# A change to a kernel

A Trainium2 kernel in raw Bass. Each change is traced through the code before it is run; then its result is given, and at the end why.

## The inputs

From the reference program:

~~~python
D_MODEL = 2048
BATCH = 1
SEQ = 512
DEPTH = 1
DEC_BATCH = 8
DEC_SEQ = 4
PAST_LEN = 2048
PAGE_SIZE = 128
MIX_WIDTH = D_MODEL
MLA_WIDTH = MIX_WIDTH // 2
CMLP_WIDTH = MIX_WIDTH - MLA_WIDTH
V_HEAD = 128
MLA_HEADS = MLA_WIDTH // V_HEAD
QK_NOPE = 128
QK_ROPE = 64
Q_RANK = 512
KV_RANK = 256
CHUNK = 128
CMLP_GW = 128
CMLP_GROUPS = CMLP_WIDTH // CMLP_GW
D_IN = Q_RANK + KV_RANK + QK_ROPE + 2 * CMLP_WIDTH
MEM_LEN = 256
MEM_HEADS = 4
MEM_HD = 128
MEM_INNER = MEM_HEADS * MEM_HD
D_FF = 4 * D_MODEL
Q_BLOCK = 128
ROPE_THETA = 10000.0
EPS = 1e-6
MLA_SCALE = (QK_NOPE + QK_ROPE) ** -0.5
kernel_name = 'hymba_mla_chunkmlp_decoder_step'
~~~

The reference program's inputs, by name, type and shape:

~~~text
x_prompt: float32 [1, 512, 2048]
x_sample: float32 [8, 4, 2048]
cache_kv_latent: float32 [1, 160, 128, 256]
cache_k_rope: float32 [1, 160, 128, 64]
cache_mem_k: float32 [1, 8, 256, 4, 128]
cache_mem_v: float32 [1, 8, 256, 4, 128]
page_table: int32 [8, 16]
mem_prompt: float32 [1, 256, 2048]
norm_mix_g: float32 [1, 2048]
w_in: float32 [1, 2048, 2880]
q_norm_g: float32 [1, 512]
w_q_up: float32 [1, 512, 1536]
kv_norm_g: float32 [1, 256]
w_uk: float32 [1, 256, 8, 128]
w_uv: float32 [1, 256, 8, 128]
v_norm_g: float32 [1, 1024]
w_spatial: float32 [1, 8, 128, 128]
b_spatial: float32 [1, 8, 128]
attn_out_g: float32 [1, 1024]
cmlp_out_g: float32 [1, 1024]
w_out: float32 [1, 2048, 2048]
norm_mem_g: float32 [1, 2048]
mem_in_g: float32 [1, 2048]
w_mem_q: float32 [1, 2048, 512]
w_mem_k: float32 [1, 2048, 512]
w_mem_v: float32 [1, 2048, 512]
w_mem_o: float32 [1, 512, 2048]
norm_ffn_g: float32 [1, 2048]
w_ffn_up: float32 [1, 2048, 8192]
w_ffn_down: float32 [1, 8192, 2048]
final_norm_g: float32 [2048]
~~~

## The kernel

This version passes the check below. Parts that the changes do not touch are left out, as marked.

~~~python
from contextlib import ExitStack
import concourse.bass as bass
from concourse import mybir
F32 = mybir.dt.float32
F32R = mybir.dt.float32r
I32 = mybir.dt.int32
ALU = mybir.AluOpType
ACT = mybir.ActivationFunctionType
AX = mybir.AxisListType.X
P = 128
D = 2048
KD = D // P
NP, NB, TS = 512, 8, 4
NS = NB * TS
TOK = NP + NS
HALF = TOK // 2
HEADS, ROPE, RT = 8, 64, 2
# ... lines 18 to 22 left out
UP_PAIRS, UP_UNITS, UP_TERMS = 32, 128, 7
DOWN_PAIRS, DOWN_OUTS, DOWN_UNITS = 32, 8, 128
FULL, SEVEN = 2, 30
EPS = 1e-6
MLA_SCALE = float((128 + ROPE) ** -0.5)
# ... lines 28 to 31 left out
U_QUP, U_KV, U_OUT, U_MEMQ, U_MEMO, U_FFN = 62, 68, 72, 104, 112, 120
U_SEVEN, U_DOWN = U_FFN + 4 * FULL, U_FFN + UP_UNITS
UNITS = U_FFN + UP_UNITS + DOWN_UNITS
DOWN_ROUNDS = DOWN_PAIRS + DOWN_OUTS - 1
ROUND_PAIRS = [range(max(0, r - DOWN_OUTS + 1), min(DOWN_PAIRS - 1, r) + 1) for r in range(DOWN_ROUNDS)]
ITEMS = [(r, p) for r in range(DOWN_ROUNDS) for p in ROUND_PAIRS[r]]
ROUND_OUT = [r % DOWN_OUTS for r in range(DOWN_ROUNDS)]
# ... lines 39 to 54 stand in the diff
STAT_NO = {s: i for i, s in enumerate(STATS)}
SQ0, ADD0 = {}, {}
_sq = _ad = 0
for _s in STATS:
# ... lines 59 to 61 left out
GAINS = {}
_g = 0
for _s, _n in (("x", 16), ("q", 4), ("kv", 2), ("v", 8), ("a", 8), ("c", 8), ("x2", 16), ("m", 16), ("x3", 16),
               ("x4", 16)):
# ... lines 66 to 68 left out
C_ID, C_ONE, C_COS, C_SIN = 0, 128, 256, 256 + TOK
# ... lines 70 to 76 left out
class Chain:
    def __init__(self, eng, sem):
        self.eng, self.sem, self.n, self.loop = eng, sem, 0, None
# ... lines 80 to 83 left out
    def enter(self, i, per):
        self.base, self.per, self.n0 = self.n, per, self.n
        self.loop, self.n = i * per + self.base, 0
    def leave(self, trips):
# ... lines 88 to 94 stand in the diff
        at_end = [ARENA]
        def place(name, shape, dt, at):
            size = 4
            for s in shape[1:]:
                size *= s
            assert at % 32 == 0 and at + size <= 229344, (name, at, size)
            return nc.alloc_sbuf_tensor_at(name, shape, dt, offset=at)
# ... lines 102 to 108 left out
        def sem(name):
            return ctx.enter_context(nc.semaphore(name))
        RAW = fixed("raw", [P, 4, 8, 128])
        HL = [fixed(f"hl{s}", [P, 2, 8, 128], F32R) for s in range(2)]
        C = fixed("consts_sb", [P, N_CONST])
        G = fixed("gains_sb", [P, N_GAINS])
        ACCA = place("head_square_sum", [P, TOK], F32, ARENA + 13312)
        S_AT = at_end[0]
        RX = fixed("rstd_x", [P, TOK])
        TMP_AT = at_end[0]
        TMP = [fixed(f"square{s}", [P, TOK]) for s in range(2)]
        ACC_AT = at_end[0]
        ACC = fixed("square_sum", [P, TOK])
# ... lines 122 to 134 left out
        HM, HN, HS, HR = HM2[:, 0:4], HN2[:, 0:4], HS2[:, 0:4], HR2[:, 0:4]
# ... lines 136 to 152 left out
        EPSC = fixed("eps", [P, 1])
        WARM = fixed("table_loads", [P, len(STATS) + 1])
        PTAB = fixed("page_ids", [1, NB * PAGES], I32)
        TB = at_end[0]
        T = TOK * 4
        XG = place("xg", [P, 2, KD, TOK], F32R, TB)
        Z = place("z", [P, Z_TILES, TOK], F32, TB + 32 * T)
        X = place("x", [P, KD, TOK], F32, TB + 32 * T)
# ... lines 161 to 173 left out
        Q = place("q_heads", [P, 12, TOK], F32, TB + 60 * T)
        KK = place("k_heads", [P, HEADS, NP], F32, TB + 63552)
        VV = place("v_heads", [P, 4, 1024], F32, TB + 79936)
# ... lines 177 to 217 left out
        def x_raw(i, side, part):
            t0, t1 = ((0, 4), (1, 6))[side]
            if i == 5:
                return [(x_term(5, t0, part), slice(0, HALF)), (x_term(5, t1, part), slice(HALF, TOK))]
# ... lines 222 to 232 left out
        UW = place("up_units", [P, 6, 8, 128], F32, ARENA)
        HLU = [place("hl_sums", [P, 2, 8, 128], F32R, TB + 38 * T), HL[1]]
        HLA = [place(f"hl_blocks{s}", [P, 2, 6, 128], F32R, TB + 32 * T + 6144 * s) for s in range(2)]
        HO = place("hidden_out", [P, 2, TOK], F32, TMP_AT)
# ... lines 237 to 247 stand in the diff
            return HB[i][:, {0: 0, 6: 1, 1: 2}[term], part, :]
        CST = [place("down_out0", [P, 2, TOK], F32, TB + 46 * T),
# ... lines 250 to 257 stand in the diff
        PMK = [place("mem_probs_spread", [P, MH, SPREAD], F32, S_AT + 4608), QMK]
        MS = place("mem_sample_probs", [P, MEM], F32, TB + 133632)
        MOR = place("mem_sample_rows", [P, 128], F32, QAS_AT + 512)
        PSUM = ctx.enter_context(nc.psum_tensor("psum", [P, 8, 512], F32))
        ident, ones = C[:, C_ID:C_ID + 128], C[:, C_ONE:C_ONE + 128]
# ... lines 263 to 270 left out
        ld_w = [sem(f"loaded_unit_slot{s}") for s in range(4)]
        ld_kt = [sem(f"loaded_page_cols{q}") for q in range(4)]
        ld_nat = sem("loaded_page_rows")
        w_hi, w_lo, w_used = sem("unit_hi"), sem("unit_lo"), sem("unit_used")
# ... lines 275 to 277 left out
        sq, added, stat_sum, root, rstd = [sem(n) for n in "squared added squares_summed rooted rstd_ready".split()]
# ... lines 279 to 312 left out
        u_s1, u_s2, u_sum, u_hi, u_lo, u_sum_lo = [
            sem(n) for n in ("up_first_sum up_second_sums up_sums up_blocks_hi up_blocks_lo up_sums_lo").split()]
        u_term, u_copied, u_ev, u_relu, h_sq = [
            sem(n) for n in "up_terms_done up_terms_copied up_evacuated up_relu hidden_squared".split()]
# ... lines 317 to 334 stand in the diff
            def load_unit(n, s, after):
                sp.wait_ge(w_lo, after)
                sp.dma_start(RAW[:, s, :, :], w_stream[bass.ds(n, 1), :, :, :].rearrange("a p b n -> (a p) b n"))\
                    .then_inc(ld_w[s], 16)
            def load_units(first, n):
                with sp.Fori(0, n // 4) as i:
                    for s in range(4):
                        load_unit(i * 4 + (first + s), s, i * 4 + (first + s + 1))
# ... lines 343 to 345 left out
            sp.wait_ge(ld_pg, 16)
            sp.wait_ge(w_used, U_QUP + 1)
# ... lines 348 to 352 left out
            for b in range(NB):
                sp.wait_ge(kt_used, b + 1)
                for q in range(4):
                    if b == 0 and q == 2:
                        sp.wait_ge(w_lo, U_OUT + 2 + 4)
# ... lines 358 to 362 left out
            sp.wait_ge(kt_used, NB + 1)
            load_unit(U_OUT + 2, 2, U_OUT + 3)
            sp.wait_ge(s_cols, NB)
            sp.wait_ge(stat_sum, STAT_NO["a"] + 1)
            load_unit(U_OUT + 3, 3, U_OUT + 4)
            load_units(U_OUT + 4, U_MEMO + 4 - U_OUT - 4)
            sp.wait_ge(w_used, U_MEMO)
            sp.dma_start(CK[:, :, :, :], mem_k_t).then_inc(ld_ck, 16)
            sp.dma_start(CV[:, :, :, :], mem_v_p).then_inc(ld_cv, 16)
# ... lines 372 to 374 left out
            sp.wait_ge(t_out, G_MEMO + KD)
            sp.dma_start(x_keep, X[:, :, :]).then_inc(st_x, 16)
            for n in (U_FFN + 6, U_FFN + 7):
                load_unit(n, n % 4, n + 1)
            def load_up(j, u):
                sp.wait_ge(u_lo, j * 4 + (u + 1))
                sp.dma_start(UW[:, u, :, :], w_stream[bass.ds(j * 4 + (U_SEVEN + u), 1), :, :, :]
                             .rearrange("a p b n -> (a p) b n")).then_inc(ld_u[u], 16)
# ... lines 383 to 445 stand in the diff
            sp.wait_ge(st_y, 16 * KD // 2)
        @block.gpsimd
        def _(pool):
            pool.sem_inc(w_lo, 4)
            def unit_low(i, s):
                pool.wait_ge(w_hi, i * 4 + (s + 1))
                nc.gpsimd.tensor_tensor(HL[s % 2][:, 1, :, :], RAW[:, s, :, :], HL[s % 2][:, 0, :, :].bitcast(F32),
                                        ALU.subtract).then_inc(w_lo, 1)
# ... lines 454 to 459 left out
            pool.wait_ge(w_used, U_KV)
            with pool.Fori(0, NB) as b:
                _, rows_of = nc.values_load_multi_w_load_instructions(
                    PTAB[0:1, bass.ds(b * PAGES, PAGES)], engines=[mybir.EngineType.Pool], min_val=0,
                    max_val=pool_n.shape[0] - 1)
                pool.wait_ge(pvs, b + 1)
                for g in range(PAGES):
                    pool.dma_start(NAT[:, g, :], pool_n[bass.ds(rows_of[g], 1), :, :]
# ... lines 468 to 470 left out
            with pool.Fori(U_OUT // 4 + 1, U_SEVEN // 4) as i:
                for s in range(4):
                    unit_low(i, s)
            pool.wait_ge(st_x, 16)
            for r in range(DOWN_ROUNDS):
                if r in DIRECT:
# ... lines 477 to 484 stand in the diff
            act.dma_start(G[:, :], gains).then_inc(ld_g, 16)
            for c in range(4):
                act.dma_start(X[:, 4 * c:4 * c + 4, :], x_t[:, 4 * c:4 * c + 4, :]).then_inc(ld_x[c], 16)
            act.dma_start(C[:, :], consts).then_inc(ld_c, 16)
            act.dma_start(MR[:, :, :], mem_t).then_inc(ld_m, 16)
            act.dma_start(PTAB[:, :], pages).then_inc(ld_pg, 16)
# ... lines 491 to 493 left out
            def hi(n):
                act.wait_ge(ld_w[n % 4], 16 * (n // 4 + 1))
                if n >= 2:
                    act.wait_ge(w_used, n - 1)
                nc.scalar.copy(HL[n % 2][:, 0, :, :], RAW[:, n % 4, :, :]).then_inc(w_hi, 1)
            def hi_loop(i, k, first, per=4):
                n = first + k
                act.wait_ge(ld_w[n % 4], (i * (per // 4) + (n // 4 + 1)) * 16)
                act.wait_ge(w_used, i * per + (n - 1))
                nc.scalar.copy(HL[n % 2][:, 0, :, :], RAW[:, n % 4, :, :]).then_inc(w_hi, 1)
            def square(name, k, src, w=TOK):
                if k == 0:
                    no = STAT_NO[name]
                    if no:
                        act.wait_ge(stat_sum, no)
                    nc.scalar.activation(ACC[:, 0:w], src, ACT.Square).then_inc(sq, 1)
# ... lines 510 to 514 left out
                nc.scalar.activation(TMP[k % 2][:, 0:w], src, ACT.Square).then_inc(sq, 1)
            def sqrt(name, dst, bank, width, w, free):
                no = STAT_NO[name]
                nc.scalar.activation(WARM[:, no:no + 1], EPSC[:, :], ACT.Sqrt)
                act.wait_ge(stat_sum, STAT_NO[name] + 1)
                for s, v in free:
                    act.wait_ge(s, v)
                if w == TOK:
                    src = PSUM[:, bank:bank + 2, 0:HALF]
                    out = dst[:, :].rearrange("p (a n) -> p a n", a=2)
                else:
                    src, out = PSUM[:, bank, 0:w], dst[:, 0:w]
                nc.scalar.activation(out, src, ACT.Sqrt, bias=EPSC[:, 0:1], scale=1.0 / width).then_inc(root, 1)
# ... lines 528 to 530 left out
            for k in range(KD):
                act.wait_ge(ld_x[k // 4], 16)
                nc.scalar.activation(XG[:, 0, k, :], X[:, k, :], ACT.Copy, scale=G[:, k:k + 1]).then_inc(xg_hi, 1)
# ... lines 534 to 557 left out
            def squares(name, first, n, at):
                for k in range(first, first + n):
                    act.wait_ge(t_out, at + k + 1)
# ... lines 561 to 638 left out
            def head_exp(h):
                act.wait_ge(nb, h + 1)
                for qb in range(4):
                    n = (qb + 1) * 128
                    last = nc.scalar.activation(PR[:, P_AT[qb]:P_AT[qb] + n], PSUM[:, qb, 0:n], ACT.Exp,
                                                bias=HN[:, qb:qb + 1], scale=MLA_SCALE,
# ... lines 645 to 709 left out
            def split_hi(name, first):
                for k in range(KD):
                    act.wait_ge(w_used, first)
                    act.wait_ge(t_out, {"x2": G_MEMQ, "x3": G_FFN}[name])
                    nc.scalar.activation(XG[:, 0, k, :], X[:, k, :], ACT.Copy,
                                         scale=G[:, GAINS[name] + k:GAINS[name] + k + 1]).then_inc(xg_hi, 1)
# ... lines 716 to 748 left out
            no = len(STATS)
# ... lines 750 to 769 left out
            def x3_square(k):
# ... lines 771 to 773 left out
                dst = TMP[k % 2] if k else ACC
                nc.scalar.activation(dst[:, :], X[:, k, :], ACT.Square).then_inc(x3_sq, 1)
            def two(t):
                return t.rearrange("p (a n) -> p a n", a=2)
            def x_blocks_hi(k):
                act.wait_ge(t_out, G_MEMO + k + 1)
                if k >= 12:
                    act.wait_ge(w_used, U_FFN)
                g = G[:, GAINS["x3"] + k:GAINS["x3"] + k + 1]
                for dst, cols in x_raw(k // 2, k % 2, 0):
                    src = X[:, k, cols]
                    last = nc.scalar.activation(dst, two(src) if len(dst.shape) == 3 else src, ACT.Copy, scale=g)
                last.then_inc(x_hi, 1)
            def scaled_block(i):
                k = 2 * i
                return nc.scalar.activation(EV[2 + i % 2][:, :], X[:, k, HALF:TOK], ACT.Copy,
                                            scale=G[:, GAINS["x3"] + k:GAINS["x3"] + k + 1])
# ... lines 791 to 805 left out
            def x_last_hi(i):
                act.wait_ge(z_sum, i + 1)
                nc.scalar.copy(x_term(i, 4, 0), x_last_raw(i)).then_inc(z_hi, 1)
            def up_blocks_hi(j, r):
                act.wait_ge(ld_u[r % 4], (j + (r // 4 + 1)) * 16)
                act.wait_ge(w_used, j * 4 + (U_SEVEN + r - 1))
                nc.scalar.copy(HLA[r % 2][:, 0, :, :], UW[:, r % 4, 2:8, :]).then_inc(u_hi, 1)
            def up_sums_hi(j, r):
                s = r % 2
                act.wait_ge(u_sum, j * 4 + (r + 1))
                nc.scalar.copy(HLU[s][:, 0, :, :], UW[:, 4 + s, :, :]).then_inc(w_hi, 1)
            def hidden_square(j):
                act.wait_ge(u_relu, j * 2 + 2)
                nc.scalar.activation(HO[:, :, :], HO[:, :, :], ACT.Square).then_inc(h_sq, 1)
# ... lines 820 to 831 left out
            for v in range(8):
# ... lines 833 to 841 left out
                if v == 1:
                    sqrt("x3", RX, 0, D, TOK, [(t_out, G_MEMQ + 4)])
                if v == 4:
                    hidden_square(0)
                if v > 4:
                    act.wait_ge(w_used, U_FFN + v)
# ... lines 848 to 851 left out
            act.wait_ge(st_x, 16)
            up_blocks_hi(0, 0)
            up_sums_hi(0, 0)
            def up_copy(j, n):
                bank, dst, free = ((0, 0, 5), (2, 2, 7), (3, 3, 6), (4, 4, 7))[n]
# ... lines 857 to 877 stand in the diff
                if first:
                    act.wait_ge(w_used, U_SEVEN)
                    x_block_again(6)
                    x_block_again(7)
                    x_last_hi(6)
                    x_last_hi(7)
# ... lines 884 to 895 stand in the diff
                    form_hi(-1)
                for n in range(4):
                    up_copy(j, n)
            up_pair(0, True, False)
            with act.Fori(1, SEVEN - 1) as j:
                up_pair(j, False, False)
            up_pair(SEVEN - 1, False, True)
            def down_copies(r):
# ... lines 904 to 916 stand in the diff
                if q < DOWN_UNITS - 1:
                    up_blocks_hi(0, n + 1)
                for r in MID_ENDS:
                    if ROUND_END[r] // 2 == q:
                        down_copies(r)
                if q < DOWN_UNITS - 1:
                    up_sums_hi(0, n + 1)
                if q == 1:
                    hidden_square(UP_PAIRS - 1)
                form_hi(q)
                for r in range(DOWN_ROUNDS):
# ... lines 928 to 937 stand in the diff
            step = Chain(dve, vch)
            tt, ts, stt = nc.vector.tensor_tensor, nc.vector.tensor_scalar, nc.vector.scalar_tensor_tensor
            nc.vector.memset(EPSC[:, :], EPS).then_inc(eps_ok, 1)
# ... lines 941 to 943 left out
            dve.sem_inc(pt_lo, 1)
            dve.sem_inc(u_lo, 4)
            dve.sem_inc(u_ev, 7)
            dve.sem_inc(st_h, 16)
            dve.sem_inc(ol, 1)
            dve.sem_inc(h_out, 1)
            dve.wait_ge(ld_g, 16)
            def accumulate(name, w=TOK):
                for k in range(1, SQUARED[name]):
# ... lines 953 to 955 left out
                    tt(ACC[:, 0:w], ACC[:, 0:w], TMP[k % 2][:, 0:w], ALU.add).then_inc(added, 1)
            def split_lo(name, base):
                for k in range(KD):
                    dve.wait_ge(xg_hi, base + k + 1)
                    g = GAINS[name] + k
                    stt(XG[:, 1, k, :], X[:, k, :], G[:, g:g + 1], XG[:, 0, k, :].bitcast(F32), ALU.mult,
                        ALU.subtract).then_inc(xg_lo, 1)
            def invert(name, dst, w=TOK):
                dve.wait_ge(root, STAT_NO[name] + 1)
                nc.vector.reciprocal(dst[:, 0:w], dst[:, 0:w]).then_inc(rstd, 1)
                dve.wait_ge(rstd, STAT_NO[name] + 1)
# ... lines 967 to 971 left out
            def z_out(g):
                dve.wait_ge(w_used, 2 * (g + 1))
                tt(two(Z[:, g, :]), banks(g), two(RX[:, :]), ALU.mult).then_inc(t_out, 1)
# ... lines 975 to 997 left out
            def normed(name, k, at, done):
                g = GAINS[name] + k
                stt(Z[:, at + k, :], Z[:, at + k, :], G[:, g:g + 1], RB[:, :], ALU.mult, ALU.mult).then_inc(done, 1)
# ... lines 1001 to 1134 left out
            for h in range(HEADS):
                src = Q[ROPE * (h % 2):ROPE * (h % 2) + ROPE, 8 + h // 2, NP:TOK].rearrange("p (b t) -> p b t", b=NB)
# ... lines 1137 to 1153 left out
            def stage_v(h, link):
                src = VV[:, :, bass.ds(h * 128, 128)]
# ... lines 1156 to 1393 left out
            def x_blocks_lo(k):
                dve.wait_ge(x_hi, k + 1)
                g = G[:, GAINS["x3"] + k:GAINS["x3"] + k + 1]
                for (lo, cols), (hi_part, _) in zip(x_raw(k // 2, k % 2, 1), x_raw(k // 2, k % 2, 0)):
                    src = X[:, k, cols]
# ... lines 1399 to 1405 left out
            def x_sums_made(i):
# ... lines 1407 to 1412 left out
                stt(s2, b0, gb, s5, ALU.mult, ALU.subtract).then_inc(x_sum, 1)
# ... lines 1414 to 1418 left out
            def x_last_made(i):
                ga, gb, a0, a1, b0, b1 = scaled_parts(i)
                dve.wait_ge(z_ready, i + 1)
                dve.wait_ge(w_used, U_FFN + 5 + i // 2)
                stt(x_last_raw(i), b1, gb, a1, ALU.mult, ALU.subtract).then_inc(z_sum, 1)
            def x_last_lo(i):
                dve.wait_ge(z_hi, i + 1)
                tt(x_term(i, 4, 1), x_last_raw(i), x_term(i, 4, 0).bitcast(F32), ALU.subtract).then_inc(z_lo, 1)
            def full_pair_out(j):
                dve.wait_ge(w_used, U_FFN + 4 * j + 4)
                dve.wait_ge(st_h, 16 * j + 16)
# ... lines 1430 to 1433 left out
            def up_sums(j, r):
                s, at = r % 2, r % 4
                w, d = UW[:, at, :, :], UW[:, 4 + s, :, :]
                dve.wait_ge(ld_u[at], (j + (r // 4 + 1)) * 16)
                if r >= 2:
                    dve.wait_ge(u_sum_lo, j * 4 + (r - 1))
                tt(d[:, 0:2, :], w[:, 0:2, :], w[:, 6:8, :], ALU.add).then_inc(u_s1, 1)
# ... lines 1441 to 1446 left out
                tt(d[:, 6:8, :], w[:, 4:6, :], d[:, 4:6, :], ALU.subtract).then_inc(u_sum, 1)
# ... lines 1448 to 1451 left out
            def up_sums_lo(j, r):
                s = r % 2
                dve.wait_ge(w_hi, j * 4 + (U_SEVEN + r + 1))
                tt(HLU[s][:, 1, :, :], UW[:, 4 + s, :, :], HLU[s][:, 0, :, :].bitcast(F32), ALU.subtract)\
                    .then_inc(u_sum_lo, 1)
# ... lines 1457 to 1460 left out
            def up_first_out(j):
                dve.wait_ge(st_h, j * 16 + (16 * FULL + 16))
                dve.wait_ge(u_copied, j * 4 + 1)
                dve.wait_ge(u_term, j * 6 + 2)
                tt(c11, term(1), e0, ALU.add).then_inc(u_ev, 1)
            def up_middle_out(j):
                dve.wait_ge(u_ev, j * 7 + 8)
                dve.wait_ge(u_term, j * 6 + 6)
                dve.wait_ge(u_copied, j * 4 + 4)
                tt(e0, term(5), e0, ALU.add).then_inc(u_ev, 1)
                dve.wait_ge(u_ev, j * 7 + 9)
                tt(e4, e0, e4, ALU.subtract).then_inc(u_ev, 1)
                dve.wait_ge(u_ev, j * 7 + 10)
                tt(e0, e0, e3, ALU.subtract).then_inc(u_ev, 1)
            def up_last_out(j):
                dve.wait_ge(u_ev, j * 7 + 11)
                dve.wait_ge(w_used, j * 4 + (U_SEVEN + 4))
                tt(c12, term(6), e0, ALU.add).then_inc(u_ev, 1)
                tt(c22, e4, e3, ALU.subtract).then_inc(u_ev, 1)
                tt(c21, e4, e2, ALU.add).then_inc(u_ev, 1)
            def up_relu(j):
# ... lines 1482 to 1505 stand in the diff
                dve.wait_ge(h_hi, 2 * p + 2)
                tt(HA[i][:, :, 1, :], HAR[i][:, :, 1, :], HA[i][:, :, 0, :].bitcast(F32), ALU.subtract)\
# ... lines 1508 to 1522 stand in the diff
                else:
                    full_pair_out(1)
                up_blocks_lo(j, 1)
                if not first:
                    up_last_out(j - 1)
                up_sums_lo(j, 1)
                if not first:
                    up_relu(j - 1)
# ... lines 1531 to 1533 left out
                    for i in (6, 7):
                        x_last_lo(i)
                for r in (2, 3, 4):
# ... lines 1537 to 1546 stand in the diff
                if i > 1:
                    for k in (2 * i - 4, 2 * i - 3):
                        if k < 12:
# ... lines 1550 to 1557 left out
            dve.sem_inc(sum_ok, 1)
            for k in range(12, 16):
                x_blocks_lo(k)
            for v in range(8):
# ... lines 1562 to 1569 left out
                if v == 1:
                    invert("x3", RX)
                if v > 4:
                    for i in (2 * v - 10, 2 * v - 9):
# ... lines 1574 to 1579 stand in the diff
            up_blocks_lo(0, 0)
            up_sums_lo(0, 0)
            up_sums(0, 1)
            up_pair(0, True, False)
            with dve.Fori(1, SEVEN - 1) as j:
# ... lines 1585 to 1594 stand in the diff
                tt(out_tiles(r)[0], term(1), e0, ALU.add).then_inc(u_ev, 1)
            def down_last_out(r):
                j, o = SEVEN + r, ROUND_OUT[r]
                _, d12, d21, d22 = out_tiles(r)
                dve.wait_ge(u_ev, 7 * j + 11)
                if r in MID_ENDS:
                    dve.wait_ge(half_used, HALVES + MID_ENDS.index(r) + 1)
                else:
                    dve.wait_ge(w_used, U_DOWN + ROUND_END[r] // 2 + 1)
                tt(d12, term(6), e0, ALU.add).then_inc(u_ev, 1)
                tt(d22, e4, e3, ALU.subtract).then_inc(u_ev, 1)
                tt(d21, e4, e2, ALU.add).then_inc(u_ev, 1)
                if r in DIRECT:
                    dve.wait_ge(u_ev, 7 * j + 14)
                    dve.wait_ge(*x_out_loaded(o))
                    tt(XO[o][:, :, :], XO[o][:, :, :], CST[r % 2][:, :, :], ALU.add).then_inc(o_sum, 1)
            def out_add(k):
# ... lines 1612 to 1618 stand in the diff
                inside = [r for r in MID_ENDS if ROUND_END[r] == 2 * q]
                after = [r for r in range(DOWN_ROUNDS) if ROUND_END[r] == 2 * q + 1]
                if q == 0:
# ... lines 1622 to 1636 stand in the diff
                if not before and q < DOWN_UNITS - 2:
                    up_sums(0, n + 2)
                if q < DOWN_UNITS - 1:
# ... lines 1640 to 1644 left out
                if q < DOWN_UNITS - 1:
                    up_sums_lo(0, n + 1)
                for r in inside:
                    up_middle_out(SEVEN + r)
                    down_last_out(r)
# ... lines 1650 to 1666 stand in the diff
                    g = GAINS["x4"] + 2 * o + d
                    stt(XO[o][:, d, :], XO[o][:, d, :], G[:, g:g + 1], RX[:, :], ALU.mult, ALU.mult).then_inc(y_ok, 1)
        @block.tensor
        def _(pe):
            mm = nc.tensor.matmul
            pe.sem_inc(kt_used, 1)
            pe.sem_inc(pvs, 1)
            def tile_block(g, slot, blk, src, k, start, stop):
                s = first_bank(g)
                for n, (wp, xp) in enumerate(PASSES):
                    for half in range(2):
                        last = mm(PSUM[:, s + half, 0:HALF], HL[slot][:, wp, blk, :],
                                  src[:, xp, k, HALF * half:HALF * (half + 1)],
                                  start=start and n == 0, stop=stop and n == 2)
                return last
            def wide_tile(g, n, i=None, per=0, tiles=0, ready=None):
# ... lines 1683 to 1686 left out
                for half in range(2):
                    pe.wait_ge(w_lo, n + half + 5 if i is None else i * per + (n + half + 5))
# ... lines 1689 to 1693 left out
                    last.then_inc(w_used, 1)
            def sum_squares(name, bank, w=TOK, acc=ACC):
                pe.wait_ge(sq, SQ0[name] + SQUARED[name])
                if name in ("a", "x2", "x3", "x4"):
                    pe.wait_ge(sum_ok, ("a", "x2", "x3", "x4").index(name) + 1)
# ... lines 1699 to 1706 left out
                last.then_inc(stat_sum, 1)
# ... lines 1708 to 1713 left out
            pe.wait_ge(root, 1)
# ... lines 1715 to 1727 left out
            def mem_k(h):
                g = G_MEMK + h
                pe.wait_ge(t_out, g - 1)
                for half in range(2):
# ... lines 1732 to 1740 left out
                    last.then_inc(w_used, 1)
# ... lines 1742 to 2035 left out
            def up_unit(j, u, first):
                s = u % 2
                for term in range(UP_TERMS):
# ... lines 2039 to 2042 left out
                    if u == 0:
# ... lines 2044 to 2046 left out
                        elif term in (0, 2, 3, 4):
                            pe.wait_ge(u_copied, j * 4 + (-3, 0, -2, -1, 0)[term])
# ... lines 2049 to 2060 left out
                last.then_inc(w_used, 1)
            for j in range(FULL):
                for u in range(4):
                    n = U_FFN + 4 * j + u
                    pe.wait_ge(w_lo, n + 5)
                    if j and u == 0:
                        pe.wait_ge(root, STAT_NO["x3"] + 1)
# ... lines 2068 to 2079 left out
                    last.then_inc(w_used, 1)
# ... lines 2081 to 2087 left out
            def down_term(q, item, term, at):
                r, p = ITEMS[item]
                s, b, pairs, j = q % 2, item % 2, ROUND_PAIRS[r], SEVEN + r
                if p == pairs[0]:
                    if term in (0, 2, 3, 4):
                        pe.wait_ge(u_copied, at(32, 4 * j + {0: -3, 2: -2, 3: -1, 4: 0}[term]))
                    else:
                        pe.wait_ge(u_ev, at(56, 7 * j + {1: 1, 5: 2, 6: 5}[term]))
                if p == r and term in (0, 2):
                    pe.wait_ge(h_lo, at(16, 2 * p + (1 if term == 0 else 2)))
# ... lines 2098 to 2107 left out
            def unit_ready(q, term, at):
                if term == 0:
                    pe.wait_ge(u_lo, at(32, 4 * SEVEN + q + 5))
                if term == 3:
                    pe.wait_ge(u_sum_lo, at(32, 4 * SEVEN + q + 1))
            def down_unit(q, at):
                if ITEMS[2 * q][0] == ITEMS[2 * q + 1][0]:
                    for term in range(UP_TERMS):
                        unit_ready(q, term, at)
                        for item in (2 * q, 2 * q + 1):
                            last = down_term(q, item, term, at)
                else:
                    for item in (2 * q, 2 * q + 1):
                        for term in range(UP_TERMS):
                            if item % 2 == 0:
                                unit_ready(q, term, at)
                            last = down_term(q, item, term, at)
                last.then_inc(w_used, 1)
            first = ITEMS.index((STEADY, 0)) // 2
            for q in range(first):
                down_unit(q, lambda k, v: v)
            with pe.Fori(0, 3) as i:
                for q in range(first, first + 32):
# ... lines 2131 to 2141 stand in the diff
           norm_mix_g, w_in, q_norm_g, w_q_up, kv_norm_g, w_uk, w_uv, v_norm_g, w_spatial, b_spatial, attn_out_g,
           cmlp_out_g, w_out, norm_mem_g, mem_in_g, w_mem_q, w_mem_k, w_mem_v, w_mem_o, norm_ffn_g, w_ffn_up,
           w_ffn_down, final_norm_g):
    import numpy as np
# ... lines 2146 to 2192 left out
    half = ROPE // 2
# ... lines 2194 to 2214 left out
    ins = {
# ... lines 2216 to 2228 left out
        "pages": a(page_table).astype(np.int32).reshape(1, -1),
        "mem_k_t": a(cache_mem_k)[0].transpose(3, 0, 2, 1),
        "mem_v_p": a(cache_mem_v)[0].reshape(NB, MB, P, MH * P).transpose(2, 0, 1, 3),
    }
    nc = bacc.Bacc("TRN2", target_bir_lowering=False, num_devices=1)
    arrays, args = {}, []
    for name, v in ins.items():
        v = np.ascontiguousarray(v)
        arrays[f"in_{name}"] = v
        args.append(nc.dram_tensor(f"in_{name}", v.shape, mybir.dt.from_np(v.dtype), kind="ExternalInput").ap())
    for i, shape in enumerate(_OUTS):
# ... lines 2240 to 2245 stand in the diff
    def rows(t):
        return np.ascontiguousarray(t.transpose(2, 1, 0)).reshape(t.shape[2], -1)
    y, kv, pe = rows(y), rows(kv), np.ascontiguousarray(pe.T)
    return (y[None, :NP], y[NP:].reshape(NB, TS, D),
# ... lines 2250 to 2254 left out
~~~

## The check

Each version is built for the chip and then run in the instruction-level simulator with its race detector on. The run must end, and the outputs must be finite and agree with the reference within bounds. A version can fail by a data race, a semaphore race, a deadlock, NaN or inf, wrong values, a read of memory that it has not written, or a refusal by the build. The simulator fills memory that was never written with NaN and refuses most reads of bytes that still belong to an earlier tile.

## Change 1, to the kernel above

~~~diff
--- before.py
+++ after.py
@@ -39,16 +39,18 @@
 ROUND_END = {r: ITEMS.index((r, ROUND_PAIRS[r][-1])) for r in range(DOWN_ROUNDS)}
 MID_ENDS = [r for r in range(DOWN_ROUNDS) if ROUND_END[r] % 2 == 0]
 STEADY = DOWN_OUTS - 1
-FORM_AT = {p: (-3, -2, -1, 1, 3, 6, 9, 12)[p] if p < 8 else 14 + 4 * (p - 8) + 1 for p in range(DOWN_PAIRS)}
+FREED = {p: p // 2 - 4 if p < 8 else ITEMS.index((p - 1, p - 8)) // 2 for p in range(DOWN_PAIRS)}
+LO_AT = {p: (-1, 0, 0, 2, 5, 8, 11, 15)[p] if p < 8 else FREED[p] + 5 for p in range(DOWN_PAIRS)}
+HI_AT = {p: max(LO_AT[p] - 1, -1) for p in range(DOWN_PAIRS)}
+LOAD_AT = {p: (2, 2, 3, 3, 5, 6, 7, 8)[p] if p < 8 else FREED[p] + 6 for p in range(DOWN_PAIRS)}
+LAST = DOWN_ROUNDS - DOWN_OUTS
 DIRECT = (DOWN_ROUNDS - 2, DOWN_ROUNDS - 1)
-OUT_ORDER = (7, 0, 1, 5, 6, 2, 3, 4)
+OUT_ORDER = (5, 6)
 UNIT_LOADS = 16 * (U_SEVEN // 4)
 HALVES, X3_SQUARED, X3_ADDED, X3_SUMS, PAGE_ROWS = 14, 16, 15, 8, 16 * NB * PAGES
-OUT_AT = [121, 123, 126]
+OUT_AT = [118, 121, 124, 126]
 def form_after(p):
-    if p < 8:
-        return U_SEVEN + 4 * SEVEN - 4 + p // 2 + 1
-    return U_DOWN + ITEMS.index((p - 1, p - 8)) // 2 + 1
+    return U_DOWN + FREED[p] + 1
 G_IN, G_MEMK, G_MEMV, G_QUP, G_KV, G_OUT, G_MEMQ, G_MEMO, G_FFN = 0, 23, 27, 28, 40, 56, 72, 76, 92
 STATS = ("x", "m", "q", "kv", "v", "c", "a", "x2", "x3", "x4")
 SQUARED = {"x": 16, "m": 16, "q": 4, "kv": 2, "v": 8, "c": 8, "a": 0, "x2": 0, "x3": 0, "x4": 0}
@@ -88,7 +90,7 @@
         assert self.n == self.per, (self.n, self.per)
         self.loop, self.n = None, self.base + trips * self.per
 def trunk(nc, w_stream, x_t, mem_t, gains, consts, w_sp_t, w_sp_4, b_sp, w_uk_t, w_uv_p, pool_t, pool_n,
-          pages, mem_k_t, mem_v_p, y_t, kv_t, pe_t, mk_t, mv_p, cv_t, x_keep, h_keep):
+          pages, mem_k_t, mem_v_p, y_t, kv_t, pe_t, mk_t, mv_p, cv_t, x_keep, h_keep, h_sums):
     with ExitStack() as ctx:
         ctx.enter_context(nc.sbuf_tensor("arena", [P, 53200], F32))
         ARENA = 16512
@@ -237,11 +239,12 @@
         EV = [place(f"half_sum{i}", [P, HALF], F32, at)
               for i, at in enumerate([QAS_AT + 4 * HALF * n for n in range(4)] + [ACC_AT])]
         assert QAS_AT + 16 * HALF <= EV_END
-        HIN = [place(f"hidden_in{b}", [P, 4, HALF], F32, TB + (42 + 2 * b) * T) for b in range(2)]
+        HSB = place("hidden_sums_out", [P, 4, HALF], F32, TB + 42 * T)
         SLOT_AT = ((14, 18), (21, 25), (48, 52), (55, 59), (62, 66), (28, 69), (0, 4), (7, 11))
         HA = [place(f"hidden_sums{i}", [P, 4, 2, HALF], F32R, TB + at[0] * T) for i, at in enumerate(SLOT_AT)]
         HAR = [place(f"hidden_sums_raw{i}", [P, 4, 2, HALF], F32, TB + at[0] * T) for i, at in enumerate(SLOT_AT)]
         HB = [place(f"hidden_terms{i}", [P, 3, 2, HALF], F32R, TB + at[1] * T) for i, at in enumerate(SLOT_AT)]
+        HBR = [place(f"hidden_terms_raw{i}", [P, 3, 2, HALF], F32, TB + at[1] * T) for i, at in enumerate(SLOT_AT)]
         def h_term(i, term, part):
             if term in (2, 3, 4, 5):
                 return HA[i][:, term - 2, part, :]
@@ -250,8 +253,9 @@
                place("down_out1", [P, 2, TOK], F32, ARENA + 32768 + 4 * C_COS)]
         assert 4 * C_COS + 8 * TOK <= 4 * N_CONST
         XO = [place(f"x_out{o}", [P, 2, TOK], F32, TB + at * T) for o, at in enumerate((16, 18, 21, 23, 25, 48, 50, 14))]
-        SQO = [place(f"out_squares{b}", [P, 2, TOK], F32, TB + (42 + 2 * b) * T) for b in range(2)]
-        ACO = place("out_square_sum", [P, 2, TOK], F32, TB + 52 * T)
+        SQO = place("out_squares", [P, 2, TOK], F32, TB + 42 * T)
+        ACO = place("out_square_sum", [P, 2, TOK], F32, TB + 44 * T)
+        SQX = {o: place(f"out_squares{o}", [P, 2, TOK], F32, TB + at * T) for o, at in ((3, 55), (4, 57), (5, 59), (6, 62))}
         TERM_BANK = (4, 5, 6, 0, 1, 2, 3)
         SPREAD = (NS + TS) * NB
         QMK = place("mem_q_spread", [P, MH, SPREAD], F32, S_AT)
@@ -317,18 +321,19 @@
         h_hi, h_lo = sem("hidden_hi"), sem("hidden_lo")
         h_step, h_sum = sem("hidden_sum_steps"), sem("hidden_sums_made")
         o_sq, o_add, o_sum = x3_sq, x3_add, x_sum
-        ld_hin, ld_xo = ld_w[0:2], ld_w[2:4]
+        ld_hin, ld_xo = ld_w, ld_w[2:4]
         ld_u = [sem(f"loaded_up_slot{s}") for s in range(4)]
-        st_x, st_h = sem("stored_x_kept"), sem("stored_hidden")
+        st_x, st_h, st_s = sem("stored_x_kept"), sem("stored_hidden"), sem("stored_hidden_sums")
         ks_ok, half_used, sum_ok = sem("sample_latents_kept"), sem("unit_half_used"), sem("residual_squares_summed")
         y_ok = sem("y_ready")
         st_out, st_y, st_mk = sem("stored_small"), sem("stored_y"), sem("stored_mem_kv")
         st_acc = (ld_nat, sem("stored_down_out"))
         def acc_stored(r):
             return st_acc[r % 2], (PAGE_ROWS, 0)[r % 2] + 16 * (r // 2 + 1)
+        def hidden_loaded(p):
+            return ld_hin[p % 4], UNIT_LOADS + 32 * (p // 4 + 1)
         def x_out_loaded(o):
-            k = OUT_ORDER.index(o)
-            return ld_xo[k % 2], UNIT_LOADS + 16 * (k // 2 + 1)
+            return ld_xo[OUT_ORDER.index(o)], UNIT_LOADS + 32 * (DOWN_PAIRS // 4) + 16
         block = ctx.enter_context(nc.Block())
         @block.sync
         def _(sp):
@@ -383,63 +388,59 @@
             def store_hidden(j):
                 sp.wait_ge(h_sq, j + 1)
                 sp.dma_start(h_keep[:, bass.ds(j * 2, 2), :], HO[:, :, :]).then_inc(st_h, 16)
+            def store_sums(j):
+                sp.wait_ge(h_sum, j + 1)
+                sp.dma_start(h_sums[:, bass.ds(j * 4, 4), :], HSB[:, :, :]).then_inc(st_s, 16)
             for u in range(4):
                 sp.wait_ge(w_lo, U_SEVEN + u + 1)
                 load_up(0, u)
                 if u == 1:
                     store_hidden(0)
+            store_sums(0)
             for u in range(4):
                 load_up(1, u)
                 if u == 1:
                     store_hidden(1)
+                    store_sums(1)
             with sp.Fori(0, SEVEN - 2) as j:
                 load_up(j + 2, 0)
                 load_up(j + 2, 1)
                 store_hidden(j + FULL)
+                store_sums(j + FULL)
                 load_up(j + 2, 2)
                 load_up(j + 2, 3)
             def load_up_unit(q):
                 sp.wait_ge(u_lo, 4 * SEVEN + q + 1)
                 sp.dma_start(UW[:, q % 4, :, :], w_stream[U_DOWN + q]).then_inc(ld_u[q % 4], 16)
             def load_hidden(p):
-                if p >= 2:
-                    sp.wait_ge(h_lo, 2 * p - 2)
+                i = p % 8
+                if p >= 4:
+                    sp.wait_ge(h_lo, 2 * (p - 4) + 2)
                 sp.wait_ge(st_h, 16 * (p + 2))
-                sp.dma_start(HIN[p % 2][:, :, :], h_keep[:, 2 * p:2 * p + 2, :].rearrange("p d (h n) -> p (d h) n", h=2))\
-                    .then_inc(ld_hin[p % 2], 16)
+                sp.wait_ge(st_s, 16 * (p + 1))
+                sp.wait_ge(w_used, form_after(p))
+                sp.dma_start(HBR[i][:, :, 1, :],
+                             h_keep[:, 2 * p:2 * p + 2, :].rearrange("p d (h n) -> p (d h) n", h=2)[:, 1:4, :])\
+                    .then_inc(ld_hin[p % 4], 16)
+                sp.dma_start(HAR[i][:, :, 1, :], h_sums[:, 4 * p:4 * p + 4, :]).then_inc(ld_hin[p % 4], 16)
             def load_x_out(o, r):
-                k = OUT_ORDER.index(o)
                 sp.wait_ge(*acc_stored(r))
-                if k >= 2:
-                    sp.wait_ge(*x_out_loaded(OUT_ORDER[k - 2]))
-                sp.dma_start(XO[o][:, :, :], x_keep[:, 2 * o:2 * o + 2, :]).then_inc(ld_xo[k % 2], 16)
-            load_hidden(0)
-            load_hidden(1)
-            load_up_unit(0)
-            load_up_unit(1)
-            store_hidden(UP_PAIRS - 2)
-            load_up_unit(2)
-            load_hidden(2)
-            load_up_unit(3)
-            load_hidden(3)
-            for q in range(4, DOWN_UNITS):
+                sp.dma_start(XO[o][:, :, :], x_keep[:, 2 * o:2 * o + 2, :]).then_inc(ld_xo[OUT_ORDER.index(o)], 16)
+            for q in range(DOWN_UNITS):
                 load_up_unit(q)
-                if q == 5:
+                if q == 1:
+                    store_hidden(UP_PAIRS - 2)
+                    store_sums(UP_PAIRS - 2)
+                if q == 8:
                     store_hidden(UP_PAIRS - 1)
-                for p in range(4, DOWN_PAIRS):
-                    if q == FORM_AT[p - 2] + 5:
+                if q == 10:
+                    store_sums(UP_PAIRS - 1)
+                for p in range(DOWN_PAIRS):
+                    if q == LOAD_AT[p]:
                         load_hidden(p)
-                if q == 121:
-                    load_x_out(7, DOWN_ROUNDS - DOWN_OUTS)
-                if q == 123:
-                    load_x_out(0, DOWN_ROUNDS - DOWN_OUTS + 1)
-                if q == 126:
-                    load_x_out(1, DOWN_ROUNDS - DOWN_OUTS + 2)
             sp.wait_ge(w_used, U_DOWN + (ITEMS.index((33, 26)) // 2 + 1))
             for o, r in ((5, DIRECT[0]), (6, DIRECT[1])):
                 load_x_out(o, r - DOWN_OUTS)
-            for o in (2, 3, 4):
-                load_x_out(o, DOWN_ROUNDS - DOWN_OUTS + 1 + o)
             for n, o in enumerate((7, 0, 1, 2, 3, 4, 5, 6)):
                 sp.wait_ge(y_ok, 2 * n + 2)
                 sp.dma_start(y_t[:, 2 * o:2 * o + 2, :], XO[o][:, :, :]).then_inc(st_y, 16)
@@ -477,8 +478,13 @@
                     continue
                 o = ROUND_OUT[r]
                 pool.wait_ge(u_ev, 7 * (SEVEN + r) + 14)
-                pool.dma_start(x_keep[:, 2 * o:2 * o + 2, :], CST[r % 2][:, :, :], accum_op=ALU.add)\
-                    .then_inc(st_acc[r % 2], 16)
+                if r < LAST:
+                    pool.dma_start(x_keep[:, 2 * o:2 * o + 2, :], CST[r % 2][:, :, :], accum_op=ALU.add)\
+                        .then_inc(st_acc[r % 2], 16)
+                else:
+                    pool.wait_ge(*acc_stored(r - DOWN_OUTS))
+                    pool.dma_start(XO[o][:, :, :], x_keep[:, 2 * o:2 * o + 2, :], accum_op=ALU.add)\
+                        .then_inc(st_acc[r % 2], 16)
         @block.scalar
         def _(act):
             act.sem_inc(pst, 1)
@@ -857,21 +863,15 @@
                 act.wait_ge(u_term, j * 6 + (bank + 1))
                 act.wait_ge(u_ev, j * 7 + free)
                 nc.scalar.copy(EV[dst][:, :], PSUM[:, TERM_BANK[bank], 0:HALF]).then_inc(u_copied, 1)
-            def hidden_terms_hi(p):
+            def hidden_hi(p):
                 i = p % 8
-                act.wait_ge(ld_hin[p % 2], UNIT_LOADS + 16 * (p // 2 + 1))
-                act.wait_ge(w_used, form_after(p))
-                nc.scalar.copy(HB[i][:, :, 0, :], HIN[p % 2][:, 1:4, :]).then_inc(h_hi, 1)
-            def hidden_sums_hi(p):
-                i = p % 8
-                act.wait_ge(h_sum, p + 1)
+                act.wait_ge(*hidden_loaded(p))
+                nc.scalar.copy(HB[i][:, :, 0, :], HBR[i][:, :, 1, :]).then_inc(h_hi, 1)
                 nc.scalar.copy(HA[i][:, :, 0, :], HAR[i][:, :, 1, :]).then_inc(h_hi, 1)
             def form_hi(q):
                 for p in range(DOWN_PAIRS):
-                    if FORM_AT[p] + 1 == q:
-                        hidden_sums_hi(p)
-                    if FORM_AT[p] == q:
-                        hidden_terms_hi(p)
+                    if HI_AT[p] == q:
+                        hidden_hi(p)
             def up_pair(j, first, final):
                 up_blocks_hi(j, 1)
                 up_sums_hi(j, 1)
@@ -884,12 +884,8 @@
                 up_blocks_hi(j, 2)
                 up_sums_hi(j, 2)
                 hidden_square(j + 1)
-                if final:
-                    form_hi(-3)
                 up_blocks_hi(j, 3)
                 up_sums_hi(j, 3)
-                if final:
-                    form_hi(-2)
                 up_blocks_hi(j, 4)
                 up_sums_hi(j, 4)
                 if final:
@@ -904,13 +900,13 @@
                 for n in range(4):
                     up_copy(SEVEN + r, n)
             def out_square(k, o):
-                if k >= 3:
-                    act.wait_ge(o_add, X3_ADDED + k - 2)
+                if k in (2, 3):
+                    act.wait_ge(o_add, X3_ADDED + k - 1)
                 if o in (5, 6):
                     act.wait_ge(o_sum, X3_SUMS + o - 4)
                 else:
-                    act.wait_ge(*x_out_loaded(o))
-                dst = SQO[k % 2] if k else ACO
+                    act.wait_ge(*acc_stored(LAST + (o + 1) % DOWN_OUTS))
+                dst = ACO if k == 0 else SQO if k < 4 else SQX[o]
                 nc.scalar.activation(dst[:, :, :], XO[o][:, :, :], ACT.Square).then_inc(o_sq, 1)
             for q in range(DOWN_UNITS):
                 n = 4 * SEVEN + q
@@ -928,10 +924,14 @@
                     if ROUND_END[r] == 2 * q + 1:
                         down_copies(r)
                 if q in OUT_AT:
-                    out_square(OUT_AT.index(q), (7, 0, 1)[OUT_AT.index(q)])
-            for k, o in enumerate((2, 3, 4, 5, 6)):
-                out_square(3 + k, o)
-            sqrt("x4", RX, 6, D, TOK, [])
+                    out_square(OUT_AT.index(q), (7, 0, 1, 2)[OUT_AT.index(q)])
+            for k, o in enumerate((3, 5, 4, 6)):
+                out_square(4 + k, o)
+            no = STAT_NO["x4"]
+            nc.scalar.activation(WARM[:, no:no + 1], EPSC[:, :], ACT.Sqrt)
+            act.wait_ge(stat_sum, no + 1)
+            nc.scalar.activation(RX[:, :].rearrange("p (a n) -> p a n", a=2), PSUM[:, 4:8:3, 0:HALF], ACT.Sqrt,
+                                 bias=EPSC[:, 0:1], scale=1.0 / D).then_inc(root, 1)
             act.wait_ge(st_out, 48)
         @block.vector
         def _(dve):
@@ -1482,24 +1482,21 @@
                 dve.wait_ge(u_ev, j * 7 + 14)
                 for d in range(2):
                     stt(HO[:, d, :], HO[:, d, :], 0.0, RX[:, :], ALU.max, ALU.mult).then_inc(u_relu, 1)
-            def hidden_differences(p):
-                i, src = p % 8, HIN[p % 2]
-                dve.wait_ge(ld_hin[p % 2], UNIT_LOADS + 16 * (p // 2 + 1))
-                dve.wait_ge(w_used, form_after(p))
-                tt(HAR[i][:, 1:3, 1, :], src[:, 1:3, :], src[:, 0:1, :].to_broadcast([P, 2, HALF]), ALU.subtract)\
+            def hidden_sums(p, first=False):
+                src = HO[:, :, :].rearrange("p d (h n) -> p (d h) n", h=2)
+                dve.wait_ge(h_sq, p + 1)
+                if not first:
+                    dve.wait_ge(st_s, p * 16)
+                tt(HSB[:, 1:3, :], src[:, 1:3, :], src[:, 0:1, :].to_broadcast([P, 2, HALF]), ALU.subtract)\
                     .then_inc(h_step, 1)
-            def hidden_fifth(p):
-                i = p % 8
-                dve.wait_ge(h_step, 2 * p + 1)
-                tt(HAR[i][:, 3, 1, :], HIN[p % 2][:, 2, :], HAR[i][:, 1, 1, :], ALU.add).then_inc(h_step, 1)
-            def hidden_second(p):
-                i = p % 8
-                dve.wait_ge(h_step, 2 * p + 2)
-                tt(HAR[i][:, 0, 1, :], HIN[p % 2][:, 3, :], HAR[i][:, 3, 1, :], ALU.subtract).then_inc(h_sum, 1)
+                dve.wait_ge(h_step, p * 2 + 1)
+                tt(HSB[:, 3, :], src[:, 2, :], HSB[:, 1, :], ALU.add).then_inc(h_step, 1)
+                dve.wait_ge(h_step, p * 2 + 2)
+                tt(HSB[:, 0, :], src[:, 3, :], HSB[:, 3, :], ALU.subtract).then_inc(h_sum, 1)
             def hidden_terms_lo(p):
                 i = p % 8
                 dve.wait_ge(h_hi, 2 * p + 1)
-                tt(HB[i][:, :, 1, :], HIN[p % 2][:, 1:4, :], HB[i][:, :, 0, :].bitcast(F32), ALU.subtract)\
+                tt(HB[i][:, :, 1, :], HBR[i][:, :, 1, :], HB[i][:, :, 0, :].bitcast(F32), ALU.subtract)\
                     .then_inc(h_lo, 1)
             def hidden_sums_lo(p):
                 i = p % 8
@@ -1508,15 +1505,9 @@
                     .then_inc(h_lo, 1)
             def form_lo(q):
                 for p in range(DOWN_PAIRS):
-                    if FORM_AT[p] + 1 == q:
+                    if LO_AT[p] == q:
                         hidden_terms_lo(p)
                         hidden_sums_lo(p)
-            def form_sums(q):
-                for p in range(DOWN_PAIRS):
-                    if FORM_AT[p] == q:
-                        hidden_differences(p)
-                        hidden_fifth(p)
-                        hidden_second(p)
             def up_pair(j, first, final):
                 if not first:
                     up_middle_out(j - 1)
@@ -1537,10 +1528,11 @@
                     up_sums(j, r)
                     up_blocks_lo(j, r)
                     up_sums_lo(j, r)
-                    if final:
-                        form_lo(r - 5)
-                        form_sums(r - 5)
+                    if r == 3:
+                        hidden_sums(j + 1)
                 up_first_out(j)
+                if final:
+                    form_lo(-1)
                 up_sums(j, 5)
             for i in range(8):
                 residual(2 * i)
@@ -1574,6 +1566,7 @@
                         x_last_made(i)
                     for i in (2 * v - 10, 2 * v - 9):
                         x_last_lo(i)
+            hidden_sums(0, True)
             dve.wait_ge(st_x, 16)
             dve.wait_ge(w_used, U_SEVEN - 1)
             up_sums(0, 0)
@@ -1585,10 +1578,13 @@
                 up_pair(j, False, False)
             up_pair(SEVEN - 1, False, True)
             def out_tiles(r):
-                return [CST[r % 2][:, d, HALF * h:HALF * h + HALF] for d in range(2) for h in (1, 0)]
+                t = CST[r % 2] if r < LAST or r in DIRECT else XO[ROUND_OUT[r]]
+                return [t[:, d, HALF * h:HALF * h + HALF] for d in range(2) for h in (1, 0)]
             def down_first_out(r):
                 j = SEVEN + r
-                if r >= 2:
+                if r in DIRECT:
+                    dve.wait_ge(*acc_stored(r - DOWN_OUTS))
+                elif 2 <= r < LAST:
                     dve.wait_ge(*acc_stored(r - 2))
                 dve.wait_ge(u_copied, 4 * j + 1)
                 dve.wait_ge(u_term, 6 * j + 2)
@@ -1612,7 +1608,7 @@
                 dve.wait_ge(o_sq, X3_SQUARED + k + 1)
                 if k > 1:
                     dve.wait_ge(o_add, X3_ADDED + k - 1)
-                tt(ACO[:, :, :], ACO[:, :, :], SQO[k % 2][:, :, :], ALU.add).then_inc(o_add, 1)
+                tt(ACO[:, :, :], ACO[:, :, :], SQO[:, :, :], ALU.add).then_inc(o_add, 1)
             for q in range(DOWN_UNITS):
                 n = 4 * SEVEN + q
                 before = [r for r in range(DOWN_ROUNDS) if ROUND_END[r] == 2 * q - 1]
@@ -1622,15 +1618,14 @@
                     up_middle_out(SEVEN - 1)
                     up_blocks_lo(0, n + 1)
                     up_last_out(SEVEN - 1)
-                    up_sums_lo(0, n + 1)
-                    up_relu(SEVEN - 1)
                     for r in inside:
                         down_first_out(r)
                         up_middle_out(SEVEN + r)
                         down_last_out(r)
+                    up_sums_lo(0, n + 1)
+                    form_lo(q)
+                    up_relu(SEVEN - 1)
                     up_sums(0, n + 2)
-                    form_lo(q)
-                    form_sums(q)
                     continue
                 for r in before:
                     up_middle_out(SEVEN + r)
@@ -1650,17 +1645,14 @@
                 if before and q < DOWN_UNITS - 2:
                     up_sums(0, n + 2)
                 form_lo(q)
-                form_sums(q)
+                if q == 4:
+                    hidden_sums(UP_PAIRS - 1)
                 if q - 1 in OUT_AT[1:]:
                     out_add(OUT_AT.index(q - 1))
                 for r in after:
                     down_first_out(r)
             up_middle_out(SEVEN + DOWN_ROUNDS - 1)
             down_last_out(DOWN_ROUNDS - 1)
-            for k in range(3, 8):
-                out_add(k)
-            dve.wait_ge(o_add, X3_ADDED + 7)
-            dve.sem_inc(sum_ok, 1)
             invert("x4", RX)
             for o in (7, 0, 1, 2, 3, 4, 5, 6):
                 for d in range(2):
@@ -2131,11 +2123,15 @@
                     down_unit(q, lambda k, v: i * k + v)
             for q in range(first + 96, DOWN_UNITS):
                 down_unit(q, lambda k, v: v)
-            pe.wait_ge(sum_ok, 4)
-            for half in range(2):
-                for d in range(2):
-                    last = mm(PSUM[:, 6 + half, 0:HALF], ones, ACO[:, d, HALF * half:HALF * half + HALF], start=d == 0,
-                              stop=d == 1)
+            pe.wait_ge(u_copied, 4 * (SEVEN + DOWN_ROUNDS - 1) + 1)
+            pe.wait_ge(o_add, X3_ADDED + 3)
+            for n, t in enumerate((ACO, SQX[3], SQX[5], SQX[4], SQX[6])):
+                if n:
+                    pe.wait_ge(o_sq, X3_SQUARED + 4 + n)
+                for half, bank in enumerate((4, 7)):
+                    for d in range(2):
+                        last = mm(PSUM[:, bank, 0:HALF], ones, t[:, d, HALF * half:HALF * half + HALF],
+                                  start=n == 0 and d == 0, stop=n == 4 and d == 1)
             last.then_inc(stat_sum, 1)
 _OUTS = [[P, KD, TOK], [P, RT, TOK], [ROPE, TOK], [P, MH, MEM], [P, MB, 512], [P, 8, NS]]
 def kernel(x_prompt, x_sample, cache_kv_latent, cache_k_rope, cache_mem_k, cache_mem_v, page_table, mem_prompt,
@@ -2240,6 +2236,7 @@
         args.append(nc.dram_tensor(f"out_{i}", shape, F32, kind="ExternalOutput").ap())
     args.append(nc.dram_tensor("x_keep", [P, KD, TOK], F32, kind="Internal").ap())
     args.append(nc.dram_tensor("h_keep", [P, 2 * UP_PAIRS, TOK], F32, kind="Internal").ap())
+    args.append(nc.dram_tensor("h_sums", [P, 4 * UP_PAIRS, HALF], F32, kind="Internal").ap())
     trunk(nc, *args)
     res = run_bass_kernel_spmd(nc, [arrays], core_ids=[0]).results[0]
     y, kv, pe, mk, mv, cv = (np.asarray(res[f"out_{i}"]) for i in range(len(_OUTS)))
~~~

### Trace

1. Hunks in order.
- Constants: FORM_AT gives way to FREED, LO_AT, HI_AT, LOAD_AT; LAST = 39-8 = 31; OUT_ORDER (5,6); OUT_AT four entries.
- `h_sums` is a new DRAM argument.
- SBUF: HIN goes; HSB at TB+42T (2T long); HBR aliases HB; SQO at 42T, ACO at 44T, SQX at 55, 57, 59, 62T.
- Semaphores: ld_hin = all four ld_w; new st_s; x_out_loaded recounted.
- SP: store_sums; load_hidden goes straight into HBR/HAR; x_out loads only for o = 5, 6.
- Pool: rounds 31..36 accumulate x_keep into XO.
- ACT: hidden_hi, form_hi, out_square, final sqrt over banks 4 and 7.
- DVE: hidden_sums into HSB, form_lo, out_tiles, moved `up_sums_lo`/`up_relu` at q = 0, waits in down_first_out.
- PE: five square tiles summed in banks 4 and 7.
- Host: the `h_sums` tensor.

2. SBUF placement of the down phase. XO7, XO0, XO1 lie in 14-20T (slot 0), XO2-4 in 21-27T (slot 1), XO5, XO6 in 48-52T (slot 2). Pair 24 (slot 0) is last read in round 31 as its first item, pair 25 in round 32, pair 26 in round 33. XO7 is first written by down_first_out(31), behind `u_term` of that round's last pair; XO2 waits for round 34. SP waits for (33,26) before XO5/XO6. SQX3 and SQX5 use slot 3 (pair 27, last round 34), and out_square(3) waits for round 35. These lifetimes are disjoint.

3. Do load and form positions deadlock? Pairs 0 and 1 load at q=2, after load_up_unit(2), which needs u_lo 123: 4 preset plus units 0..118, so up_pair(29), r=2. form_hi(-1) handles pairs 0, 1, 2; pair 2 loads at q=3, needing u_lo 124 (r=3), and w_used U_DOWN-2. ACT has already issued hi for r=3 and r=4, so DVE and PE can proceed. Pair 8: FREED = 28//2 = 14, load at 20 (u_lo 141, DVE iteration 15), hi 18, lo 19, first need at item 43, unit 21. Pair 31's sums are made at q=4 after hidden_square(31) at ACT q=1, and stored at SP q=10. No cycle appears.

4. Load semaphores. Each pair adds 32 to ld_w[p%4], and the wait takes both DMAs. `sp.wait_ge(h_lo, 2 * (p - 4) + 2)` orders a slot's next loads after the previous wait. For o=5 the base is 8*32, plus 16; pair 30 was consumed in round 30 before SP passes unit 117. These counts agree.

5. HSB reuse in the loop. hidden_sums(p) waits h_sq p+1 and st_s 16p; p=1 waits 16, after store_sums(0). h_step is 2p+1, then 2p+2, before the dependent reads. HO is rewritten by DVE only after these reads. SP issues store_sums(j+2) after load_up(j+2,1), and loads (j+1,2) and (j+1,3) are already out, so up_pair(j+1), r=3 is reachable.

6. The first HSB write: who owns TB+42T then? `X = place("x", [P, KD, TOK], F32, TB + 32 * T)` covers 32T..48T, one T per tile, so HSB (42T..44T) is exactly X[10] and X[11]. SP reads them with `sp.dma_start(x_keep, X[:, :, :]).then_inc(st_x, 16)`. DVE now runs:
`hidden_sums(0, True)`
`dve.wait_ge(st_x, 16)`
The write precedes the wait.

7. Does another wait close it? hidden_sums(0) waits only h_sq >= 1; first=True skips st_s. h_sq comes from ACT's hidden_square(0) at v == 4, behind u_relu. ACT's own `act.wait_ge(st_x, 16)` follows its v loop, so it lends nothing. x_last_made(5) at v=7 waits w_used U_FFN+7, so unit U_FFN+6 has loaded; SP issued that load after the x_keep copy. That is issue order: the Trainium skill's DMA page says completion is not FIFO per issuing engine, and names the completion semaphore as the ordering a kernel has. By that page a later descriptor's completion does show that earlier reads on the same engine ended, so stale bytes are unlikely on silicon, but no semaphore edge exists. Some v-loop lines are left out; no printed line there waits on st_x. The DMA read and the DVE write are therefore unordered by anything printed. Were X overwritten early, x_keep, the residual, would also be wrong.

8. Pool accumulation. In rounds 31..36 DVE no longer waits acc_stored(r-2): `elif 2 <= r < LAST`. DMA 29 and DMA 31 share st_acc[1]; pool's r=31 waits only acc_stored(23). Does anything see DMA 29 whole before DMA 31 issues? No printed line does. SP's acc_stored(29) comes after unit 117, while ACT's acc_stored(31) is at q=118. Rounds 31 and 33 are ordered, since ACT waits at q=118 before copying round 33 (end 240, unit 120). Rounds 33 and 35 are not: round 35 ends at 249, unit 124, and its down_copies run before out_square(2, 1) in ACT iteration 124. So the wait for 33 can be filled partly by increments of 35. The Trainium skill's DMA page warns of exactly two in-flight DMAs sharing one semaphore. This is a second fault, a semaphore race, late in the run.

9. Squares and final sum. k=1,2,3 share SQO; k=2 waits o_add 16, after add 1 at DVE q=122; add 3 is at q=127. PE waits o_add 18 and u_copied 4*68+1, which frees bank 4 (term 0 of round 38). The last matmul group starts each bank once, at n=0, d=0. `PSUM[:, 4:8:3, 0:HALF]` names banks 4 and 7, a regular step along the partition and fp32 reads on ACT, which are legal. SQX[6] is counted by o_sq 24, the eighth square.

10. q = 0 order. Round 0 ends in item 0, needing only unit 0's weights, whose lows were made in up_pair(29). ACT copies round 0 before up_sums_hi, so the moved up_sums_lo meets its w_hi. up_relu(29) waits u_ev 217, already passed.

11. Weighing. Two orderings are missing. The earlier is the first HSB write over X[10..11] ahead of the st_x wait; it lies on every schedule because it is program order. The st_acc sharing comes far later. The remaining doubt is whether the checker credits same-queue DMA order, or whether an unseen line adds an edge. The forecast is a data race on X/HSB, with the semaphore race behind it.

Verdict before the run: it fails with a data race (chance of passing: 17 in 100).

### Result

The version failed with a semaphore race.

~~~text
SemaphoreRace: Pool (I-3119) increments semaphore 123:loaded_page_rows from 2336 to 2352 and is not ordered after Activation (I-5596)'s wait for it >= 2336, which can be met by Pool (I-3113) (incremented it to 2336) and also by this update: on hardware the wait may pass after either.
~~~

## Trying a fix

`loaded_page_rows` is `st_acc[0]`, based at 2048. So 2336 is `acc_stored(34)`, awaited by ACT in `out_square(3, 2)` at q = 126, and 2352 is round 36's Pool DMA. Round 36 ends at item 252, unit 126. ACT runs `down_copies(36)` before that wait, so DVE can raise `u_ev` and Pool can issue DMA 36 with DMA 34 still unfinished. With LAST = 31 the change also dropped DVE's `acc_stored(r - 2)` wait. The trigger is 126 in `OUT_AT`. Step 8 found the same shape for rounds 33 and 35 (item 249, unit 124), but stopped short of 34 and 36; there a left-out DVE line likely supplies the order. A repair must put each ACT wait in a unit before the copies of the round two later. Moving both entries earlier does that and keeps the overlapping accumulations.

~~~diff
--- before.py
+++ after.py
@@ -49,5 +49,5 @@
 UNIT_LOADS = 16 * (U_SEVEN // 4)
 HALVES, X3_SQUARED, X3_ADDED, X3_SUMS, PAGE_ROWS = 14, 16, 15, 8, 16 * NB * PAGES
-OUT_AT = [118, 121, 124, 126]
+OUT_AT = [118, 121, 123, 125]
 def form_after(p):
     return U_DOWN + FREED[p] + 1
~~~

ACT's waits for rounds 33 and 34 now precede its copies of rounds 35 and 36, on which their Pool DMAs depend. DVE's adds follow to q = 124 and 126; `SQO` reuse still waits for 16 and 17 adds, so no cycle shows. The late SP and DVE waits for rounds 29 and 30 likely follow ACT's for 31 and 32, SP's through `u_lo` and DVE's through `u_hi`. Those waits, and an ordering of the first `HSB` write that the checker does not accept, are the remaining risks. Chance of passing: 77 in 100.

The patched version passed the check.

The pass confirms that no race remains for the checker; the patched version was not run on a chip. The patch cures the fault: ACT's wait for round 34 now precedes `down_copies(36)`. The tries' "A repair must put each ACT wait in a unit before the copies" is too strong: restoring DVE's wait before round 36 would order it too. Moving 124 to 123 was not tested alone and, by the tries' guess at a left-out DVE line, may be unneeded. ACT meets both waits one unit earlier.

## Why change 1 failed

The deciding rule is in the message and in the Trainium skill's DMA page: with two DMAs in flight on one semaphore, the threshold may pass before the first has landed. A chip could therefore square a partly accumulated `XO[2]` (not run).

Before the change, `down_first_out` waited `acc_stored(r - 2)` before each round r from 2 on, so the earlier DMA had landed whole before the next one on its semaphore was issued.

The trace in hindsight. Step 8 had the mechanism but called only 33 and 35 unordered, with a doubt over 29 and 31, and missed 34 and 36. Step 11 ranked it second. The claim that 33 and 35 are unordered is unsupported and likely false. `down_last_out(35)` must stand in the omitted DVE lines below `if q < DOWN_UNITS - 1:`. If `up_blocks_lo` comes first there, as it comes before `up_last_out` at q = 0, DVE at q = 125 needs ACT's `up_blocks_hi` of iteration 125, which follows `out_square(2, 1)`.

Step 6 read the program order rightly, but steps 7 and 11 were wrong to forecast an X/HSB race from it: the patched version keeps that order and passes. Step 7 set the page's reading guarantee aside. `x_last_made(5)` waits for U_FFN+7, which implies the load of U_FFN+6, queued on SP behind the `x_keep` copy. Both span 128 partitions, and within one ring a later packet's write comes after an earlier packet's read. Likely the checker credits this, or an omitted line gives the order.

Step 8's doubt over 29 and 31 likely closes too. Before SP's `acc_stored(29)` comes `load_up_unit(127)`, needing unit 123's blocks, hence ACT past q = 118 and its wait for `acc_stored(31)`.

To carry over. When a change drops a wait between successive DMAs on one shared semaphore, check every remaining threshold wait on both parities. The next DMA's issue must be ordered after that wait, or after all the increments that the wait counts, as the dropped DVE wait ordered it; or the wait must follow one that already saw the next DMA whole. Count the waiting engine's own program order within the iteration.
